# A change to a kernel

A Trainium2 kernel in Tile. Each change is traced through the code before it is run; then its result is given, and at the end why.

## The inputs

From the reference program:

~~~python
D_MODEL = 2048
BATCH = 1
SEQ = 512
DEPTH = 1
CTX_LEN = 256
GRID_W = 64
D_MIX = D_MODEL
S5_WIDTH = D_MIX // 2
S5_GROUP = 16
S5_GROUPS = S5_WIDTH // S5_GROUP
S5_STATE = 64
DN_WIDTH = D_MIX - S5_WIDTH
DN_HEAD_DIM = 128
DN_HEADS = DN_WIDTH // DN_HEAD_DIM
DN_CONV = 5
DN_CHUNK = 64
N_IN = S5_WIDTH + 4 * DN_WIDTH + 4 * DN_HEADS
N_EXPERTS = 16
EXPERT_FF = D_MODEL // 2
EC_CAPACITY_FACTOR = 2
DEEPNORM_ALPHA = (2 * DEPTH) ** 0.25
DEEPNORM_BETA = (8 * DEPTH) ** -0.25
LN_EPS = 1e-5
RMS_EPS = 1e-6
kernel_name = "hybrid_s5_gdn_ec_dit_trunk"
_first_inputs = setup_inputs
_narrow_inputs = setup_inputs
~~~

The reference program's inputs, by name, type and shape:

~~~text
x: float32 [1, 512, 2048]
c: float32 [1, 2048]
ctx: float32 [1, 256, 2048]
c_ctx: float32 [2048]
ada_w: float32 [1, 2048, 12288]
ada_b: float32 [1, 12288]
w_in: float32 [1, 2048, 5152]
w_out: float32 [1, 2048, 2048]
s5_lam_re: float32 [1, 2, 64, 64]
s5_lam_im: float32 [1, 2, 64, 64]
s5_log_step: float32 [1, 2, 64]
s5_b_re: float32 [1, 2, 64, 64, 16]
s5_b_im: float32 [1, 2, 64, 64, 16]
s5_c_re: float32 [1, 2, 64, 16, 64]
s5_c_im: float32 [1, 2, 64, 16, 64]
s5_d: float32 [1, 1024]
s5_glu_w: float32 [1, 1024, 1024]
s5_glu_b: float32 [1, 1024]
dn_conv_w: float32 [1, 5, 3072]
dn_a_log: float32 [1, 2, 8]
dn_dt_bias: float32 [1, 2, 8]
dn_norm_w: float32 [1, 128]
ln1_g: float32 [1, 2048]
ln1_b: float32 [1, 2048]
ln2_g: float32 [1, 2048]
ln2_b: float32 [1, 2048]
router_w: float32 [1, 2048, 16]
exp_w1: float32 [1, 16, 2048, 1024]
exp_w3: float32 [1, 16, 2048, 1024]
exp_w2: float32 [1, 16, 1024, 2048]
~~~

## The kernel

This version passes the check below. Parts that the changes do not touch are left out, as marked.

~~~python
import itertools, math
PR=[12, 12, 5, 10, 3]
from contextlib import ExitStack
import numpy as np
import concourse.bass as bass
import concourse.tile as tile
from concourse import mybir
from concourse.masks import make_identity
F32 = mybir.dt.float32
F32R = mybir.dt.float32r
I32 = mybir.dt.int32
AF = mybir.ActivationFunctionType
# ... lines 13 to 17 left out
D = 2048
# ... lines 19 to 22 left out
KT = D // 128
# ... lines 24 to 35 left out
def mp(K, shape=(128, 4, 128), tag="mp"):
    return K.ps.tile(list(shape), F32, name=tag, tag=tag, bufs=K.banks[tag])
def pp(K, n=512):
    t = K.ps.tile([128, 512], F32, name="pp", tag="pp", bufs=K.banks["pp"])
    return t[:, :n]
def rsqrt(K, pool, y, x, shape, tag="rs"):
# ... lines 42 to 51 left out
def exp_acc(K, pool, y, x, shape, tag="xa"):
# ... lines 53 to 77 left out
def constants(K):
    nc = K.nc
    cp = K.const
    K.ident = cp.tile([128, 128], F32, name="ident")
    make_identity(nc, K.ident)
    with K.tc.tile_pool(name="ctmp", bufs=1) as tp:
# ... lines 84 to 86 left out
        K.sel32 = cp.tile([128, 32], F32, name="sel32")
        nc.vector.tensor_scalar(K.sel32, i2, 0.0, None, op0=ALU.is_equal)
        K.sel16 = K.sel32[:, 0:16]
# ... lines 90 to 92 left out
        K.eye16 = cp.tile([128, 16], F32, name="eye16")
        nc.vector.tensor_scalar(K.eye16, i16, 0.0, None, op0=ALU.is_equal)
# ... lines 95 to 97 left out
        K.par = cp.tile([128, 2], F32, name="par")
        nc.vector.tensor_scalar(K.par[:, 0:1], t, 0.0, None, op0=ALU.is_equal)
        nc.vector.tensor_scalar(K.par[:, 1:2], t, 16.0, None, op0=ALU.is_equal)
        K.i16 = cp.tile([96, 16, 16], F32, name="i16")
        g = tp.tile([96, 16, 16], I32, name="tg")
        nc.gpsimd.iota(g, pattern=[[1, 16], [-1, 16]], base=0, channel_multiplier=0)
        nc.vector.tensor_scalar(K.i16, g, 0.0, None, op0=ALU.is_equal)
    K.half = cp.tile([128, 2], F32, name="half")
    nc.gpsimd.memset(K.half, 0.0)
    nc.gpsimd.memset(K.half[0:64, 0:1], 1.0)
    nc.gpsimd.memset(K.half[64:128, 1:2], 1.0)
# ... lines 109 to 115 left out
    K.cT = K.const.tile([128, KT, 32], F32, name="cT", tag="cT")
# ... lines 117 to 129 left out
    K.cols = K.const.tile([128, 128], F32, name="cols")
# ... lines 131 to 142 left out
    K.glub = K.const.tile([128, 8], F32, name="glub")
    nc.scalar.activation(K.glub, pc[:, 0:8], AF.Copy, scale=0.5)
    K.nw = K.const.tile([128, 1], F32, name="nw")
# ... lines 146 to 148 left out
    K.cw = K.const.tile([128, 5, 24], F32, name="cw")
# ... lines 150 to 152 left out
    K.gbias = K.const.tile([64, 1], F32, name="gbias")
    K.nega = K.const.tile([64, 1], F32, name="nega")
# ... lines 155 to 160 left out
    exp_acc(K, p0, K.nega, al, [64, 1], tag="na")
    nc.vector.tensor_scalar(K.nega, K.nega, -1.0, None, op0=MUL)
def ada_chunk(K, I, pool, c0, nk=8, bufs=2):
# ... lines 164 to 166 left out
    for k0 in range(0, KT, nk):
        aw = pool.tile([128, nk, 512], F32, name="aw", tag="aw", bufs=bufs)
        nc.sync.dma_start(aw, ap(src, c0 + k0 * 128 * 6 * D, [[6 * D, 128], [128 * 6 * D, nk], [1, 512]]))
# ... lines 170 to 181 left out
def ada_cols(K, I, pool, c0, dst, m, **kw):
# ... lines 183 to 188 left out
    yield from ()
def ada_vec(K, I, pool, c0, dst, m, nk, bufs):
# ... lines 191 to 193 left out
    for k0 in range(0, KT, nk):
        aw = pool.tile([128, nk, 512], F32, name="aw", tag="aw", bufs=bufs)
        nc.sync.dma_start(aw, ap(I["ada_w"], c0 + k0 * 128 * 6 * D, [[6 * D, 128], [128 * 6 * D, nk], [1, 512]]))
# ... lines 197 to 202 left out
        if AVY:
            yield
# ... lines 205 to 213 left out
def ada_pair(K, I, pool, c0, dst, n):
# ... lines 215 to 219 left out
    for k0 in range(0, KT, nk):
        aw = pool.tile([128, 512 * AWK[1]], F32, name="aw", bufs=AWB)[:, 0:2 * w * nk].rearrange("p (k s c) -> p k s c", k=nk, s=2)
        for s in range(2):
            nc.sync.dma_start(aw[:, :, s], ap(src, (1 - s) * D + c0 + k0 * 128 * 6 * D, [[6 * D, 128], [128 * 6 * D, nk], [1, w]]))
# ... lines 224 to 233 left out
def phase_in(K, I, accp, keep):
# ... lines 235 to 239 left out
    with K.tc.tile_pool(name="p0", bufs=1) as p0:
# ... lines 241 to 246 left out
        def columns(xt, k0, n, load):
            c0 = 128 * (k0 % 4)
            if load:
                for b in range(4):
                    nc.sync.dma_start(xt[:, b, c0:c0 + load], ap(I["x"], 16 * b * D + 128 * k0, [[D, 16], [64 * D, 8], [1, load]]))
                nc.sync.dma_start(xt[:, 4:6, c0:c0 + load], ap(I["ctx"], 128 * k0, [[D, 128], [128 * D, 2], [1, load]]))
# ... lines 253 to 263 left out
        for k0, n in steps:
# ... lines 265 to 309 left out
def split_w(K, src, off, pitch, nk, M=128, pool=None):
# ... lines 311 to 325 left out
def proj_steps(K, I, c0, ctx, S):
    S.pl = pp(K)
    S.pc = pp(K, NC) if ctx else None
    for k0 in range(0, KT, K.wk):
# ... lines 330 to 335 left out
        yield
def proj(K, I, c0, ctx):
    S = Ctx()
# ... lines 339 to 341 left out
def proj_store(K, I, which, h):
    nc = K.nc
    ctx = which in (1, 2)
    S = Ctx()
    yield from proj_steps(K, I, 1024 + 1024 * which + 128 * h, ctx, S)
# ... lines 347 to 375 left out
    K.tm = K.gtp.tile([128, 6, 128], F32, name="tm")
# ... lines 377 to 398 left out
        V.tensor_scalar(q, q, K.nega, None, op0=MUL)
# ... lines 400 to 407 left out
    K.neg = K.gtp.tile([128, 6, 64], F32, name="neg")
# ... lines 409 to 424 left out
    K.ZW = []
    for i in range(2):
        K.ZW.append((K.dn.tile([128, 12, 128], F32, name=f"zw{i}"), K.dn.tile([128, 6, 64], F32, name=f"xt{i}")))
    K.M32 = K.dn.tile([128, 12, 32], F32, name="m32")
# ... lines 429 to 434 left out
def dn_front(K, h, S):
# ... lines 436 to 442 left out
    yield
    gc = [tm[:, :, 32 * d + h] for d in range(2)]
    be = [tm[:, :, 64 + 32 * d + h] for d in range(2)]
    S.kd = dn.tile([128, 2, 6], F32, name="kd", bufs=3)
    S.gl = dn.tile([128, 2, 6], F32, name="gl", bufs=3)
    dts = []
    for d in range(2):
# ... lines 450 to 459 left out
        G.affine_select(dt, dt, pattern=[[0, 6], [1, 128]], compare_op=ALU.is_ge, fill=-1e30, base=0, channel_multiplier=-1)
# ... lines 461 to 464 left out
    yield
    ss = dn.tile([128, 10], F32, name="ss")
    S.rn = rn = dn.tile([128, 10], F32, name="rn", bufs=3)
    S.kn = kn = dn.tile([128, 6, 128], F32, name="kn", bufs=3)
    for a, n in HALVES:
# ... lines 470 to 475 left out
        yield
    S.qT = qT = dn.tile([128, NL], F32, name="qT", bufs=2)
    conv_silu(K, h, [(rawq[:, :NL], 0, NL)], qT, rawq, V)
    yield
# ... lines 480 to 487 left out
    yield
    S.kT = kT = dn.tile([128, NT], F32, name="kT", bufs=1)
    for a, n in HALVES:
# ... lines 491 to 494 left out
        yield
    S.U = U = dn.tile([128, 12, 128], F32, name="U", bufs=2)
    for a, n in HALVES:
# ... lines 498 to 506 left out
        yield
    us = K.us[h % 2]
    nc.sync.dma_start(ap(us, 0, [[128, 128], [UP, 12], [1, 128]]), U)
    S.Ub = dn.tile([96, 16, 16], F32, name="Ub", tag="dO", bufs=2)
    nc.sync.dma_start(S.Ub, ap(us, 0, [[UP // 8, 96], [128, 16], [1, 16]]))
    S.qk = qk = dn.tile([128, 2, 4, 128], F32, name="qk", bufs=2)
    dq = qk[:, 1]
    G.tensor_tensor(dq, gb[:, 0:4], bc(gc[1][:, 0:4][:, :, None], [128, 4, 128]), op=SUB)
    G.affine_select(dq, dq, pattern=[[0, 4], [-1, 128]], compare_op=ALU.is_ge, fill=-1e30, base=0, channel_multiplier=1)
# ... lines 516 to 522 left out
    yield
def dn_values(K, h, S):
# ... lines 525 to 532 left out
    yield
    S.qd = []
# ... lines 535 to 538 left out
    yield
    S.vt = vt = dn.tile([128, 6, 128], F32, name="vt", bufs=2)
    for a, n in HALVES:
# ... lines 542 to 545 left out
        yield
def dn_inverse(K, h, S):
# ... lines 548 to 556 left out
    for m in range(15, 0, -1):
# ... lines 558 to 560 left out
        if m % 5 == 0:
            yield
# ... lines 563 to 568 left out
    for pr in range(2):
# ... lines 570 to 579 left out
    yield
# ... lines 581 to 584 left out
    yield
# ... lines 586 to 597 left out
    yield
# ... lines 599 to 606 left out
    yield
# ... lines 608 to 626 left out
    yield
# ... lines 628 to 635 left out
    yield
# ... lines 637 to 643 left out
    yield
def dn_scan(K, h, S):
# ... lines 646 to 652 left out
    S.po = po = mp(K, tag="po")
# ... lines 654 to 667 left out
    yield
    first = True
    for i in range(6):
        for d in range(2):
# ... lines 672 to 694 left out
            yield
    yield from dn_finish(K, h, S)
def dn_finish(K, h, S):
# ... lines 698 to 707 left out
    yield
# ... lines 709 to 718 left out
    rsqrt(K, dn, f, so, [128, 4], tag="ro")
    V.tensor_tensor(f, f, sc, op=MUL)
    on = S.qk[:, 0]
# ... lines 722 to 725 left out
    S.zs = zs
    if h + 8 < PARTS[-1][0]:
        nc.sync.dma_start(K.dnd[h], zs)
    yield
def chain(*gens):
    for g in gens:
        yield from g
def merge(*parts):
    live = [[g, n, 0] for g, n in parts]
    while live:
        e = min(live, key=lambda x: x[2] / x[1])
        e[2] += 1
        try:
            next(e[0])
# ... lines 740 to 911 left out
def s5_lags(K, sp, bt, pO, bb, cT):
# ... lines 913 to 919 left out
    for i in range(2):
# ... lines 921 to 923 left out
        for d in range(2):
            A.activation(Bz[:, :, :, :, d], b4, AF.Copy, scale=K.half[:, 1 - d:2 - d])
# ... lines 926 to 946 left out
    K.ds5 = sp.tile([128, 16], F32, name="ds5")
# ... lines 948 to 952 left out
        pr = bc(pw[:, :, 0, g:g + 4].rearrange("p j g -> p g j")[:, :, :, None], sh)
# ... lines 954 to 961 left out
def s5_states(K, sp, VT):
# ... lines 963 to 965 left out
    for q in range(32):
# ... lines 967 to 991 left out
        yield
# ... lines 993 to 1024 left out
        py = mp(K, (128, 4, 64))
# ... lines 1026 to 1040 left out
    K.nc.gpsimd.tensor_tensor(lo, src, hi.bitcast(F32), op=SUB)
# ... lines 1042 to 1066 left out
def s5_glu(K, I, pool):
# ... lines 1068 to 1076 left out
    yield
    for m in range(8):
        pz = pp(K)
        for k0 in range(0, 8, 4):
# ... lines 1081 to 1090 left out
        yield
def mix_tiles(K, I, k0, n, hi, lo):
    c = max(1, 4 // n)
    for m0 in range(0, KT, c):
        wh, wl = split_w(K, I["w_out"], 128 * m0 + k0 * 128 * D, D, n, M=128 * c)
        for j in range(c):
# ... lines 1097 to 1100 left out
            yield m0 + j, pz
def mix_parts(K, I, gp, parts):
    nc = K.nc
    V, A = nc.vector, nc.scalar
    for k0, n in parts:
# ... lines 1106 to 1109 left out
        for m, pz in mix_tiles(K, I, k0, n, hi, lo):
# ... lines 1111 to 1119 left out
            yield
def ada_rest(K, I):
    nc = K.nc
    cols = [K.const.tile([128, KT, 1], F32, name=f"ada{s}") for s in range(2, 6)]
    K.g1, K.sh2, K.sc2, K.g2 = cols
    for s, dst in zip(range(2, 6), cols):
        for ch in range(4):
            f = ada_vec if 4 * (s - 2) + ch in AV else ada_cols
            yield from f(K, I, K.ada, s * D + ch * 512, dst[:, 4 * ch:4 * ch + 4], 1, nk=K.nka[0], bufs=K.nka[1])
            yield
    nc.vector.tensor_scalar(K.sc2, K.sc2, 1.0, None, op0=ADD)
    yield
# ... lines 1132 to 1135 left out
    K.A = K.const.tile([128, KT], F32, name="colA")
    K.B = K.const.tile([128, KT], F32, name="colB")
# ... lines 1138 to 1140 left out
    K.wr_ = pool.tile([128, KT, 32], F32, name="wrt")
    r = K.const.tile([128, 512], F32, name="rt", tag="cT")
    K.sW, K.aff, K.slot = (r[:, o:o + n * NE].rearrange("p (a e) -> p a e", e=NE) for o, n in ((0, 2), (32, 4), (96, 4)))
    K.iota64 = r[:, 160:224]
# ... lines 1145 to 1163 left out
    K.ln2 = r[:, 224:256].rearrange("p (a k) -> p a k", a=2)
# ... lines 1165 to 1188 left out
    K.mv = p3.tile([128, 4, 2], F32, name="mv")
# ... lines 1190 to 1192 left out
    K.rstd = p3.tile([128, 4], F32, name="rstd")
# ... lines 1194 to 1212 left out
    V.tensor_tensor(l, pl, l, op=SUB)
    V.tensor_tensor(l, l, bc(K.rstd[:, :, None], sh), op=MUL)
    V.tensor_tensor(l, l, bc(K.sW[:, 1:2, :], sh), op=ADD)
    mx = p3.tile([128, 4], F32, name="lmx")
    V.tensor_reduce(mx, l, axis=AX.X, op=ALU.max)
    V.tensor_tensor(l, l, bc(mx[:, :, None], sh), op=SUB)
    e = p3.tile(sh, F32, name="lex")
    exp_acc(K, p3, e, l, sh)
    V.tensor_reduce(mx, e, axis=AX.X, op=ADD)
    V.reciprocal(mx, mx)
    V.tensor_tensor(K.aff, e, bc(mx[:, :, None], sh), op=MUL)
    pt = mp(K, (NE, 4, 128))
    for b in range(4):
        T.transpose(pt[:, b], K.aff[:, b], K.ident)
    w = p3.tile([NE, NL], F32, name="wk", tag="yT", bufs=3)
    V.tensor_copy(w.rearrange("e (r w) -> e w r", r=8), pt.rearrange("e b (w r) -> e (b w) r", r=8))
    m8 = p3.tile([NE, 8], F32, name="m8", bufs=2)
    for i in range(8):
        V.max(out=m8, in_=w)
        V.match_replace(out=w, in_to_replace=m8, in_values=w, imm_value=-1.0)
    s = p3.tile([NE, NL], F32, name="sl", tag="yT", bufs=3)
    c = p3.tile([NE, NL], F32, name="cu", tag="yT", bufs=3)
    sl = p3.tile([NE, NL], F32, name="slt", tag="yT", bufs=3)
    one = p3.tile([NE, 1], F32, name="one16")
    nc.gpsimd.memset(one, 1.0)
    V.tensor_scalar(s, w, 0.0, None, op0=ALU.is_lt)
    V.tensor_tensor_scan(c, bc(one, [NE, NL]), s, 0.0, op0=MUL, op1=ADD)
    V.tensor_tensor(c, c, s, op=MUL)
    V.tensor_scalar(sl.rearrange("e (w r) -> e r w", r=8), c.rearrange("e (r w) -> e r w", r=8), -1.0, None, op0=ADD)
    pt = mp(K, (128, 4, NE))
    for b in range(4):
        T.transpose(pt[:, b], sl[:, 128 * b:128 * b + 128], K.ident[:NE, :NE])
    V.tensor_copy(K.slot, pt)
def gather(K, pr, ep, S):
    nc = K.nc
    V, A, T = nc.vector, nc.scalar, nc.tensor
    oh = ep.tile([128, 4, 2, 64], F32, name="oh")
    for a in range(2):
        V.tensor_tensor(oh[:, :, a], bc(K.iota64[:, None, :], [128, 4, 64]), bc(K.slot[:, :, 2 * pr + a:2 * pr + a + 1], [128, 4, 64]), op=ALU.is_equal)
    S.oh = ohf = oh.rearrange("p b a s -> p b (a s)")
    S.selT = ep.tile([128, KT, 128], F32, name="selT")
    for q in range(4):
        pg = pp(K).rearrange("p (a b) -> p a b", a=4)
        for j in range(4):
            k = 4 * q + j
            for b in range(4):
                T.matmul(pg[:, j], K.y[:, k, b], ohf[:, b], start=(b == 0), stop=(b == 3))
        for j in range(4):
            k = 4 * q + j
            A.activation(S.selT[:, k], pg[:, j], AF.Identity, scale=K.A[:, k:k + 1], bias=K.B[:, k:k + 1])
        yield
def load(K, shape, src, gate=None, n=None):
    if gate is None and K.pre:
        return K.pre.pop(0)
    i, K.nw_ = K.nw_, K.nw_ + 1
    if 0 <= i - K.nws < NWX:
        t = K.wy.tile(shape, F32, name=f"wy{i}")
    else:
        t = K.ws.tile(shape, F32, name="ws", tag="ws", bufs=K.nws)
    if gate is not None:
        K.nc.gpsimd.tensor_copy(t[:, 0, 0:1], gate)
    t = t[:, :n]
    K.nc.sync.dma_start(t, src)
    return t
def load_in(K, I, pr, k0, w, a, gate=None):
    return load(K, [128, 2, FF], ap(I[("exp_w1", "exp_w3")[w]], (2 * pr + a) * D * FF + k0 * 128 * FF, [[FF, 128], [128 * FF, 2], [1, FF]]), gate)
def begin(K, I, gates):
    n = len(K.pre)
    for i, g in enumerate(gates, n):
        K.pre.append(load_in(K, I, 0, 2 * (i // 4), i // 2 % 2, i % 2, g))
def slots(K, pr, S):
    V, A, T = K.nc.vector, K.nc.scalar, K.nc.tensor
    S.G = K.ep2.tile([128, NL], F32R, name="G")
    pg = pp(K)
    for b in range(4):
        T.transpose(pg[:, 128 * b:128 * b + 128], S.oh[:, b], K.ident)
    A.copy(S.G, pg)
    pg = pp(K, 2)
    for b in range(4):
        T.matmul(pg, S.oh[:, b], K.aff[:, b, 2 * pr:2 * pr + 2], start=(b == 0), stop=(b == 3))
# ... lines 1293 to 1299 stand in the diff
        ws = {}
        for w in range(2):
# ... lines 1302 to 1307 stand in the diff
                    for a in range(2):
                        T.matmul(acc4[2 * w + c][64 * a:64 * a + 64], S.selT[:, k, 64 * a:64 * a + 64], ws[w, a][:, kk, 512 * c:512 * c + 512],
                                 start=(k == 0), stop=(k == KT - 1), tile_position=(0, 64 * a))
        if k0 + 2 < KT:
            fill(k0 // 2 + 1)
def hidden(K, S, fill):
    nc = K.nc
    V, A, T = nc.vector, nc.scalar, nc.tensor
    acc4 = S.acc4
    hid = K.ep2.tile([128, 2, 512], F32, name="hid", tag="row", bufs=2)
    for c in range(2):
        A.activation(hid[:, c], acc4[c], AF.Tanh, scale=0.5)
        V.scalar_tensor_tensor(hid[:, c], hid[:, c], 1.0, acc4[c], op0=ADD, op1=MUL)
        V.scalar_tensor_tensor(hid[:, c], hid[:, c], 0.5, acc4[2 + c], op0=MUL, op1=MUL)
    fill()
    S.hT = K.ep2.tile([128, 8, 128], F32, name="hT")
    for c in range(2):
        pt = pp(K).rearrange("p (a b) -> p a b", a=4)
        for j in range(4):
            T.transpose(pt[:, j], hid[:, c, 128 * j:128 * j + 128], K.ident)
        A.copy(S.hT[:, 4 * c:4 * c + 4], pt)
def load_out(K, I, pr, a, f, n, c0, w):
    return load(K, [128, n, w], ap(I["exp_w2"], (2 * pr + a) * D * FF + f * 128 * D + c0, [[D, 128], [128 * D, n], [1, w]]))
def expert_out(K, I, pr, S, fill):
    T = K.nc.tensor
    step = 0
    for h in range(2):
        acc = [mp(K, (128, 512)) for _ in range(2)]
        for f0 in range(0, 8, 2):
            ws = [load_out(K, I, pr, a, f0, 2, 1024 * h, 1024) for a in range(2)]
            for f in range(2):
                for c in range(2):
                    for a in range(2):
                        T.matmul(acc[c][64 * a:64 * a + 64], S.hT[:, f0 + f, 64 * a:64 * a + 64], ws[a][:, f, 512 * c:512 * c + 512],
                                 start=(f0 + f == 0), stop=(f0 + f == 7), tile_position=(0, 64 * a))
            step += 1
            if step < 8:
                fill(step)
        for c in range(2):
            gated(K, S, 2 * h + c, acc[c])
    fill(8)
def expert_last(K, I, pr, S):
    T = K.nc.tensor
    acc = [mp(K, (128, 512)) for _ in range(2)]
    for f0 in range(0, 8, 2):
        ws = [load_out(K, I, pr, a, f0, 2, 0, 1024) for a in range(2)]
        for f in range(2):
            for c in range(2):
                for a in range(2):
                    T.matmul(acc[c][64 * a:64 * a + 64], S.hT[:, f0 + f, 64 * a:64 * a + 64], ws[a][:, f, 512 * c:512 * c + 512],
                             start=(f0 + f == 0), stop=(f0 + f == 7), tile_position=(0, 64 * a))
    for c in range(2):
        gated(K, S, c, acc[c])
    step = 0
    finish_rows(K)
    K.fin = []
    for c in range(2, 4):
        acc = mp(K, (128, 512))
        for f0, n in ((0, 4), (4, 4)) if c == 2 else ((0, 4), (4, 2), (6, 2)):
            ws = [load_out(K, I, pr, a, f0, n, 512 * c, 512) for a in range(2)]
            for f in range(n):
                for a in range(2):
                    T.matmul(acc[64 * a:64 * a + 64], S.hT[:, f0 + f, 64 * a:64 * a + 64], ws[a][:, f], start=(f0 + f == 0), stop=(f0 + f == 7),
                             tile_position=(0, 64 * a))
            if step < 3:
                scatter_chunk(K, S, step)
            for b in ((0,), (1, 2), (3,), ())[min(step, 3)]:
                fin = mp(K, (128, 512), "po") if b == 0 else pp(K) if b == 3 else mp(K, (128, 512))
                T.matmul(fin, K.ident, K.acc[:, b, 1536:2048], start=True, stop=False)
                K.fin.append(fin)
            step += 1
        gated(K, S, c, acc, c == 3)
    scatter_chunk(K, S, 3, True)
def gated(K, S, c, acc, end=False):
    nc = K.nc
    t = K.ep2.tile([128, 2, 512], F32R, name="yp", tag="row", bufs=2)
    y = K.ep2.tile([128, 512], F32, name="ypf")
    nc.vector.scalar_tensor_tensor(y, acc, S.gc, K.g2r[:, 512 * c:512 * c + 512], op0=MUL, op1=MUL)
    nc.scalar.copy(t[:, 0], y)
    (nc.vector if end else nc.gpsimd).tensor_tensor(t[:, 1], y, t[:, 0].bitcast(F32), op=SUB)
    S.yp[c] = t
def scatter_chunk(K, S, c, end=False):
    s = slice(512 * c, 512 * c + 512)
    t = S.yp.pop(c)
    for b in range(4):
        ps = K.fin[b] if end else pp(K)
        for i in range(2):
            K.nc.tensor.matmul(ps, S.G[:, 128 * b:128 * b + 128], t[:, i], start=not end and i == 0, stop=i == 1)
        if not end:
            K.nc.vector.tensor_tensor(K.acc[:, b, s], K.acc[:, b, s], ps, op=ADD)
        if K.st2 is not None:
            K.nc.vector.bn_stats(K.st2[:, b, c], ps if end else K.acc[:, b, s])
            if not end:
                K.nc.gpsimd.tensor_tensor(K.acc[:, b, s], K.acc[:, b, s], K.lg2[:, s], op=MUL)
def on_rows(K, dst, cols, scale=1.0, n=4):
    for q in range(n):
        pt = pp(K)
        for j in range(4):
            K.nc.tensor.transpose(pt[:, 128 * j:128 * j + 128], bc(cols[:, 4 * q + j:4 * q + j + 1], [128, 128]), K.ident)
        K.nc.scalar.activation(dst[:, 512 * q:512 * q + 512], pt, AF.Copy, scale=scale)
# ... lines 1408 to 1413 stand in the diff
        lg = pool.tile([128, 8, 128], F32, name="ln1g", tag="row", bufs=2)
        on_rows(K, lg.rearrange("p k c -> p (k c)"), K.cols[:, 96 + 8 * h:104 + 8 * h], ALPHA, 2)
        s = slice(1024 * h, 1024 * h + 1024)
# ... lines 1417 to 1425 stand in the diff
    G = nc.gpsimd
    t = K.yh("ln2", F32).rearrange("p (a q) n -> p a (q n)", a=4)
    K.lg2, K.x6 = t[:, 0], t[0:6, 1]
    for i, nm in enumerate(("ln2_g",) * 4 + ("ln2_b",) * 2):
        nc.sync.dma_start(K.x6[i:i + 1], I[nm][None, :])
    i6 = t[0:6, 2, 40:41].bitcast(I32)
    K.s6 = t[0:6, 2, 32:34]
    G.iota(i6, pattern=[[0, 1]], base=0, channel_multiplier=1)
    nc.vector.tensor_single_scalar(i6, i6, 1, op=ALU.bitwise_and)
    nc.vector.tensor_scalar(K.s6[:, 0:1], i6, 1.0, None, op0=MUL)
    nc.vector.tensor_scalar(K.s6[:, 1:2], i6, -2.0, 1.0, op0=MUL, op1=ADD)
    K.n6 = t[:, 2, 0:24].rearrange("p (b r) -> p b r", b=4)
    G.memset(K.n6, 1.0)
    on_rows(K, K.lg2, K.ln2[:, 0])
def finish_rows(K):
    nc = K.nc
    K.row6 = K.ws.tile([128, D], F32R, name="row6", tag="ws", bufs=K.nws)[0:6]
    nc.scalar.copy(K.row6, K.x6)
    nc.gpsimd.tensor_scalar(K.x6, K.x6, K.s6[:, 0:1], 1.0, op0=MUL, op1=MUL)
    nc.vector.scalar_tensor_tensor(K.row6, K.row6.bitcast(F32), K.s6[:, 1:2], K.x6, op0=MUL, op1=ADD)
def finish(K, I, O, ep):
    nc = K.nc
    V, A, T = nc.vector, nc.scalar, nc.tensor
    mv = ep.tile([128, 4, 2], F32, name="mv2")
    for b in range(4):
        V.bn_aggr(mv[:, b], K.st2[:, b].rearrange("p a b -> p (a b)"))
    ve = ep.tile([128, 4], F32, name="ve2")
    rs = ep.tile([128, 4], F32, name="rs2")
    V.tensor_scalar(ve, mv[:, :, 1], 1e-5, None, op0=ADD)
    rsqrt(K, ep, rs, ve, [128, 4])
    nm = ep.tile([128, 4], F32, name="nm2")
    nh = ep.tile([128, 4], F32R, name="nh2", tag="ve2")
    V.scalar_tensor_tensor(nm, mv[:, :, 0], -1.0, rs, op0=MUL, op1=MUL)
    V.tensor_copy(nh, nm)
    V.tensor_copy(K.n6[:, :, 0:2], bc(nh.bitcast(F32)[:, :, None], [128, 4, 2]))
    V.tensor_tensor(K.n6[:, :, 2:4], bc(nm[:, :, None], [128, 4, 2]), bc(nh.bitcast(F32)[:, :, None], [128, 4, 2]), op=SUB)
    pt = mp(K)
    for b in range(4):
        T.transpose(pt[0:6, b, :], K.n6[:, b], K.ident)
    l6 = K.ep2.tile([128, 4, 128], F32R, name="l6", tag="ypf")[0:6]
    A.copy(l6, pt[0:6])
    s = slice(1536, 2048)
    for b in range(4):
        V.scalar_tensor_tensor(K.acc[:, b, s], K.fin[b], rs[:, b:b + 1], K.lg2[:, s], op0=MUL, op1=MUL)
    for b in range(4):
        for h in range(2):
            for c in (2 * h, 2 * h + 1):
                s = slice(512 * c, 512 * c + 512)
                x = K.acc[:, b, s]
                ps = pp(K) if c % 2 else mp(K, (128, 512))
                T.matmul(ps, l6[:, b], K.row6[:, s], start=True, stop=True)
                if c == 3:
                    V.tensor_tensor(x, x, ps, op=ADD)
                elif c == 0 and b:
                    w = ep.tile([128, 512], F32, name="w6", tag="oh")
                    A.activation(x, x, AF.Copy, scale=rs[:, b:b + 1])
                    A.copy(w, ps)
                    nc.gpsimd.tensor_tensor(x, x, w, op=ADD)
                else:
                    V.scalar_tensor_tensor(x, x, rs[:, b:b + 1], ps, op0=MUL, op1=ADD)
            s = slice(1024 * h, 1024 * h + 1024)
            nc.sync.dma_start(ap(O, 16 * b * D + 1024 * h, [[D, 16], [64 * D, 8], [1, 1024]]), K.acc[:, b, s])
def hybrid_trunk_kernel(tc, I, O):
    nc = tc.nc
    K = Ctx()
    K.nc, K.tc = nc, tc
    with ExitStack() as es:
        P = lambda *a, **k: es.enter_context(tc.tile_pool(*a, **k))
        K.const = P(name="const", bufs=1)
        pss = ExitStack()
        K.ps = pss.enter_context(tc.tile_pool(name="psp", bufs=1, space=PSUM))
        K.adb = "pp"
        K.banks = dict(mp=1, pp=1, early=4, tr=2)
        dr = P(name="dr", bufs=1, space=DRAM)
        K.xTd = dr.tile([128, KT, NL], F32, name="xTd")
        K.gsc = dr.tile([64, NT], F32, name="gsc")
        K.pab = dr.tile([128, NT], F32, name="pab")
        K.us = [dr.tile([12 * UP], F32, name=f"us{i}") for i in range(2)]
        K.z16 = [[dr.tile([96, 256], F32, name=f"z16{i}{w}") for w in range(2)] for i in range(2)]
        K.dnd = dr.tile([8, 128, NL], F32, name="dnd")
        K.pj = [dr.tile([128, NT], F32, name=f"pj{i}") for i in range(32)]
        K.us5 = dr.tile([G5, 16, 8, 96], F32, name="us5")
        K.tp = dr.tile([4, 8, 16, 2, 128], F32, name="tp5")
        K.tb = dr.tile([16, 16, 4, 2, 128], F32, name="tb5")
        K.cl = [dr.tile([128, 8, 2, 128], F32, name=f"cl5{i}") for i in range(8)]
        K.lmd = dr.tile([128, 256], F32, name="lmd")
        K.k2 = dr.tile([G5, 16, 2, 9, 16], F32, name="k2")
        K.gd = dr.tile([8, 128, NL], F32, name="gd")
        K.s5d = dr.tile([8, 128, NL], F32, name="s5d")
        K.yd = dr.tile([G5, 16, 8, 64], F32, name="yd")
# ... lines 1516 to 1519 left out
        K.yh = lambda name, dt=F32R: yhp.tile([128, KT, NL], dt, name=name, tag="yh")
        ws = es.enter_context(ExitStack())
        K.wp = ws.enter_context(right("w"))
        K.nsp, K.sv = 0, SV[0]
        K.wb, K.wk = (2,2), 4
        hl, hc, us, mos, adas, vk, vh = (ExitStack() for _ in range(7))
        hinl = hl.enter_context(right("hinl"))
        K.up = us.enter_context(right("u"))
        hinc = hc.enter_context(right("hinc"))
        K.hin = [(K.yh("hi"), hinl.tile([128, KT, NL], F32R, name="lo")),
                 tuple(hinc.tile([128, KT, NC], F32R, name=w) for w in ("hic", "loc"))]
# ... lines 1531 to 1537 left out
        K.wx = None
# ... lines 1539 to 1543 left out
        K.wx = wxs.enter_context(right("wx"))
        pss.close()
        K.ps = pss.enter_context(tc.tile_pool(name="psx", bufs=1, space=PSUM, reuse_waits="tile"))
        K.adb = "ada"
        K.sv = SV[1]
        K.banks = dict(mp=4, pp=3, ada=1)
        ada = ada_rest(K, I)
        K.nka = NKB
        with right("ada1") as K.ada:
            for _ in range(NN[0]):
                next(ada)
            with left("s5par") as base:
                with left("s5tmp") as tmp:
                    pars = s5_prep(K, I, base, tmp, *par)
                for _ in range(NN[1]):
                    next(ada)
# ... lines 1560 to 1564 left out
                for _ in range(NN[2]):
                    next(ada)
                for _ in range(NN[3]):
                    next(ada)
# ... lines 1569 to 1573 left out
            with left("s5a") as t:
                st = s5_states(K, t, VT)
                for i, (_, n, _) in enumerate(CHAINS):
                    for _ in range(n // 2):
                        next(st)
# ... lines 1579 to 1585 left out
            with left("s5b") as t2:
                s5_outputs(K, t2, VT, Y)
        vh.close()
        K.gtp = vk.enter_context(left("gtp"))
        with left("glu") as gp:
            s5_gelu(K, gp)
            gates(K, gp)
        for h in range(8):
            merge((proj_store(K, I, 1, h), 1))
            merge((proj_store(K, I, 2, h), 1))
        for w, h in PRE:
            merge((proj_store(K, I, w, h), 1))
        wxs.close()
        hc.close()
        pss.close()
        K.ps = pss.enter_context(tc.tile_pool(name="psy", bufs=1, space=PSUM, reuse_waits="tile"))
        K.banks = dict(zip(('front','inv','scan0','scan1','po','pp','ada'), [1, 1, 1, 1, 1, 2, 1]))
        with left("dn") as K.dn:
            K.dnb = 2
            dn_persist(K)
            K.wx = K.dn
            K.sv = SV[2]
            Sh = [Ctx() for _ in range(8)]
            todo = REST
            for t in range(10):
                run = []
                if 0 <= t - 2 < 8:
                    run.append((dn_scan(K, t - 2, Sh[t - 2]), PR[0]))
                if 0 <= t - 1 < 8:
                    run.append((dn_inverse(K, t - 1, Sh[t - 1]), PR[1]))
                    run.append((dn_values(K, t - 1, Sh[t - 1]), PR[2]))
                if t < 8:
                    run.append((dn_front(K, t, Sh[t]), PR[3]))
                if todo:
                    now, todo = todo[:4], todo[4:]
                    run.append((chain(*(proj_store(K, I, w, h) for w, h in now)), PR[4] * len(now)))
                elif K.hin:
                    K.hin = None
                    us.close()
                    hl.close()
                    K.mo = mos.enter_context(right("mo"))
                    gp = mos.enter_context(right("mix"))
                    ad = adas.enter_context(right("ada2"))
                merge(*run)
            K.ada = ad
            K.nka = NKA
            merge((ada, (17 - NA) * AR), (chain(s5_glu(K, I, gp), mix_parts(K, I, gp, PARTS[:2])), 42))
            adas.close()
            zp = mos.enter_context(right("zp"))
            router_prep(K, I, zp)
            K.opz = operand(zp, PARTS[-1][1], "z")
            merge((mix_parts(K, I, gp, PARTS[2:-1]), 17))
            for i, k in enumerate(range(PARTS[-1][0], 16)):
                split_op(K, K.opz[0][:, i], K.opz[1][:, i], Sh[k - 8].zs)
        K.wx = None
        vk.close()
        pss.close()
        K.ps = P(name="psz", bufs=1, space=PSUM, reuse_waits="tile")
        K.banks = dict(mp=4, pp=3, po=1)
        K.nws = NWS
        K.ws = P(name="ws", bufs=1, reuse_waits="tile")
        with tc.tile_pool(name="p3", bufs=1, reuse_waits="tile") as p3:
            i64 = p3.tile([128, 64], I32, name="i64")
            nc.gpsimd.iota(i64, pattern=[[1, 64]], base=0, channel_multiplier=0)
            nc.vector.tensor_copy(K.iota64, i64)
            K.pre, K.nw_ = [], 0
            begin(K, I, [K.Y[:, 15 - (NG - 1 - i) * YS, 0:1] for i in range(NG)])
            plog = mixer_out(K, I, p3)
            mos.close()
            ws.close()
            wy = ExitStack()
            K.wy = wy.enter_context(right("wy"))
            route(K, plog, p3)
        with tc.tile_pool(name="ep", bufs=1, reuse_waits="tile") as ep, ExitStack() as e2s:
            es.enter_context(tc.manual_schedule(engines={mybir.EngineType.PE}))
            K.st2 = None
            S = [Ctx() for _ in range(8)]
            nxt = gather(K, 0, ep, S[0])
            next(nxt)
            for pr in range(8):
# ... lines 1666 to 1684 stand in the diff
                    K.st2 = ep.tile([128, 4, 4, 6], F32, name="st2")
                    expert_last(K, I, pr, S[pr])
                    break
# ... lines 1688 to 1696 stand in the diff
                            scatter_chunk(K, S[pr], c)
                            next(nxt)
                expert_out(K, I, pr, S[pr], fill_out)
            finish(K, I, O, ep)
_INS = ["x", "c", "ctx", "c_ctx", "ada_w", "ada_b", "w_in", "w_out", "s5_lam_re", "s5_lam_im", "s5_log_step",
        "s5_b_re", "s5_b_im", "s5_c_re", "s5_c_im", "s5_d", "s5_glu_w", "s5_glu_b", "dn_conv_w", "dn_a_log",
        "dn_dt_bias", "dn_norm_w", "ln1_g", "ln1_b", "ln2_g", "ln2_b", "router_w", "exp_w1", "exp_w3", "exp_w2"]
_WHOLE = ("x", "c", "ctx", "c_ctx")
_OUTS = [((1, NL, D), "float32")]
def kernel(**inputs):
    import concourse.bacc as _bacc
    from concourse.bass_utils import run_bass_kernel_spmd as _run
    nc = _bacc.Bacc("TRN2", target_bir_lowering=False, num_devices=1)
    arrays, I = {}, {}
    for name in _INS:
        a = np.ascontiguousarray(inputs[name])
        arrays[f"in_{name}_dram"] = a
        t = nc.dram_tensor(f"in_{name}_dram", a.shape, mybir.dt.from_np(a.dtype), kind="ExternalInput").ap()
        I[name] = t if name in _WHOLE else t[0]
    outs = []
    for i, (shape, dtype) in enumerate(_OUTS):
        outs.append(nc.dram_tensor(f"out_{i}_dram", shape, mybir.dt.from_np(np.dtype(dtype)), kind="ExternalOutput").ap())
    with tile.TileContext(nc, schedule_with_timeline_sim=True) as tc:
        hybrid_trunk_kernel(tc, I, outs[0])
    r = _run(nc, [arrays], core_ids=[0])
    return r.results[0]["out_0_dram"]
~~~

## The check

Each version is built for the chip and then run in the instruction-level simulator with its race detector on. The run must end, and the outputs must be finite and agree with the reference within bounds. A version can fail by a data race, a semaphore race, a deadlock, NaN or inf, wrong values, a read of memory that it has not written, or a refusal by the build. The simulator fills memory that was never written with NaN and refuses most reads of bytes that still belong to an earlier tile. Tile gives a tile its slot at its first write; tiles of one tag take their slots in the order in which the code first writes them, while other ready work may be reordered; a deadlock over slots is found when the kernel is built.

## Change 1, to the kernel above

~~~diff
--- before.py
+++ after.py
@@ -1293,7 +1293,7 @@
     S.gc = K.ep2.tile([128, 1], F32, name="gc", bufs=2)
     for a in range(2):
         V.tensor_copy(S.gc[64 * a:64 * a + 64], pg[64 * a:64 * a + 64, a:a + 1])
-def expert_in(K, I, pr, S, fill):
+def expert_in(K, I, pr, S, fill, half=lambda step: None):
     T = K.nc.tensor
     S.acc4 = acc4 = [mp(K, (128, 512)) for _ in range(4)]
     for k0 in range(0, KT, 2):
@@ -1302,6 +1302,8 @@
             for a in range(2):
                 ws[w, a] = load_in(K, I, pr, k0, w, a)
         for w in range(2):
+            if w:
+                half(k0 // 2)
             for kk in range(2):
                 k = k0 + kk
                 for c in range(2):
@@ -1408,6 +1410,9 @@
 def acc_start(K, I, pool):
     nc = K.nc
     K.acc = pool.tile([128, 4, D], F32, name="acc")
+    K.g2r = pool.tile([128, D], F32, name="g2r", tag="g2r")
+    on_rows(K, K.g2r, K.g2[:, :, 0])
+    yield
     lb = K.ws.tile([128, 2, FF], F32, name="ln1b", tag="ws", bufs=K.nws).rearrange("p a b -> p (a b)")
     on_rows(K, lb, K.cols[:, 112:128], ALPHA)
     for h in range(2):
@@ -1417,9 +1422,6 @@
         for b in range(4):
             nc.vector.tensor_tensor(K.acc[:, b, s].rearrange("p (k c) -> p k c", k=8), K.y[:, 8 * h:8 * h + 8, b], lg, op=MUL)
             (nc.vector if b % 2 else nc.gpsimd).tensor_tensor(K.acc[:, b, s], K.acc[:, b, s], lb[:, s], op=ADD)
-    yield
-    K.g2r = pool.tile([128, D], F32, name="g2r", tag="g2r")
-    on_rows(K, K.g2r, K.g2[:, :, 0])
     yield
 def finish_prep(K, I, ep):
     nc = K.nc
@@ -1666,19 +1668,17 @@
                 S[pr].yp = {}
                 def fill_in(step):
                     if pr == 0:
-                        if step in (1, 3, 5):
-                            next(nxt)
-                    elif step == 2:
+                        return
+                    if step == 2:
                         scatter_chunk(K, S[pr - 1], 2)
                         slots(K, pr, S[pr])
                         scatter_chunk(K, S[pr - 1], 3)
                     elif pr == 7 and step == 4:
                         finish_prep(K, I, ep)
-                expert_in(K, I, pr, S[pr], fill_in)
+                expert_in(K, I, pr, S[pr], fill_in, lambda step: next(nxt) if pr == 0 and step in (1, 3, 5) else None)
                 if pr == 0:
                     wy.close()
                     K.ep2 = e2s.enter_context(right("ep2"))
-                    slots(K, pr, S[pr])
                 nxt = gather(K, pr + 1, ep, S[pr + 1]) if pr < 7 else iter(())
                 hidden(K, S[pr], lambda: next(nxt, None))
                 if pr == 7:
@@ -1688,9 +1688,14 @@
                 if pr == 0:
                     begun = acc_start(K, I, K.ep2)
                 def fill_out(step):
-                    if pr == 0 and step in (1, 2):
-                        next(begun)
-                    if step == 3:
+                    if pr == 0:
+                        if step == 1:
+                            slots(K, pr, S[pr])
+                        if step in (2, 4):
+                            next(begun)
+                        if step == 8:
+                            next(nxt)
+                    elif step == 3:
                         next(nxt)
                     if step == (8 if pr == 0 else 7):
                         for c in range(2):
~~~

### Trace

1. The hunks, in the diff's order.
 - `expert_in` gains a parameter `half`, with a default that does nothing.
 - `expert_in` calls `half(k0 // 2)` between the `w = 0` and `w = 1` matmuls.
 - `acc_start` writes `K.g2r` first and yields. The `lb`, `lg` and `K.acc` work then follows, up to a final yield.
 - The old `g2r` block at the end of `acc_start` goes.
 - `fill_in` returns at once for `pr == 0`. The `gather(0)` steps move into the `half` lambda, on tags `oh`, `selT` and `pp`.
 - `slots(K, pr, S[pr])` after `ep2` opens is removed for `pr == 0`. It touches `S.oh`, `G`, `gc` and `pp`.
 - `fill_out` for `pr == 0` now calls `slots` at step 1, `next(begun)` at steps 2 and 4, and `next(nxt)` at step 8.

2. Does the new place for the `gather(0)` steps still produce `selT` before it is read? One `next(nxt)` runs before the loop, so q = 0 fills k 0..3. The loop has k0 = 0, 2, ..., 14, which is steps 0..7, and step s reads `S.selT[:, k]` for k = 2s and 2s+1. `half(1)` runs q = 1 (k 4..7) inside step 1, and k = 4 is first read in step 2. `half(3)` runs q = 2 (k 8..11), first read in step 4. `half(5)` runs q = 3 (k 12..15), first read in step 6. Every column is written before its first reader. The lambda's `nxt` is still `gather(0)`, because the rebinding comes after `expert_in` returns.

3. Do the inserted matmuls disturb open accumulation groups? `acc4` holds four `mp` tiles and `banks` gives `mp=4, pp=3, po=1`, so `gather`'s `pg = pp(K)` is in another bank. The Trainium skill's PSUM page says that a starting matmul clears written bits only in its own bank and the quadrants it writes. The open `acc4` groups therefore keep theirs.

4. `acc_start` order. `expert_out` calls `fill(step)` for steps 1..7 and ends with `fill(8)`. Step 2 writes `K.g2r` and step 4 does the `lb` and `lg` work on `K.acc`. The first reader of `g2r` is `gated(K, S, 0, acc[0])`, after the h = 0 loop, and that loop ends with step 4. `S.gc` would be written at step 1, also ahead of `gated`. `scatter_chunk` for pair 0 comes at step 8, after `K.acc` is written. By program order these reads all have their writers.

5. Number of `gather(1)` steps. `hidden` calls `fill()` once, which is q = 0. `fill_out(8)` calls `next(nxt)` for q = 1, then the loop over c in 0, 1 calls `scatter_chunk` and `next(nxt)`, for q = 2 and 3. That makes four yields for four values of q, so no StopIteration arises.

6. The moved `slots` read of `S.oh`. `slots` has
 `T.transpose(pg[:, 128 * b:128 * b + 128], S.oh[:, b], K.ident)` and
 `T.matmul(pg, S.oh[:, b], K.aff[...], ...)`.
 `S.oh` comes from `oh = ep.tile([128, 4, 2, 64], F32, name="oh")`. The pool is `tc.tile_pool(name="ep", bufs=1, reuse_waits="tile")` and the call passes no `bufs`, so the tag `oh` has one slot of 4·2·64·4 = 2048 bytes per partition. Does a second `oh` get written between the first one's gather and the moved `slots`?

7. Running pair 0 by hand:
 (a) `gather(0)` writes oh0 into the single slot, and its last matmuls on oh0 are at `half(5)`.
 (b) `wy.close()` runs and `ep2` opens; `slots` is no longer called here.
 (c) `nxt = gather(K, 1, ep, S[1])`.
 (d) `hidden(K, S[0], lambda: next(nxt, None))` reaches `fill()`, which enters `gather(1)`. This writes oh1 with two `V.tensor_tensor(oh[:, :, a], ...)` and issues 4·4 = 16 matmuls reading `ohf[:, b]` of oh1.
 (e) `hidden` transposes into `S.hT`.
 (f) `expert_out` runs its f0 = 0 matmuls, then `fill_out(1)` calls `slots(K, 0, S[0])`, which reads oh0.
 So oh1 is first written at (d), while oh0 still has readers at (f).

8. Could the scheduler bring (f) ahead of (d)? oh1 takes the slot at its first write, which needs oh0 released, and a release depends on all accessors of the tile. Those include the four transposes and four matmuls of `slots(0)`, all on TensorE. The loop is preceded by `es.enter_context(tc.manual_schedule(engines={mybir.EngineType.PE}))`, so TensorE keeps the code's order. In that order the 16 matmuls of `gather(1)` stand before the `slots(0)` transposes. The waits form a cycle: the VectorE write of oh1 waits for the release of oh0; that release waits for `slots(0)` on TensorE; `slots(0)` stands behind the `gather(1)` matmuls; those matmuls wait for the VectorE write of oh1. Reordering on VectorE cannot break it, since the edge that blocks is TensorE's own order.

9. Might the two tiles have different slots? Both come from the same line with the same name and pool, and nothing gives `oh` a second buffer. `finish` also borrows the tag through `tag="oh"`, with an equal 2048 bytes and again no extra buffer. `reuse_waits="tile"` appears on pools whose tags have a single buffer; nothing printed makes it add slots.

10. For the other pairs the order holds. With `pr >= 1`, `fill_in(2)` calls `slots(K, pr, S[pr])` inside `expert_in`, before `nxt = gather(K, pr + 1, ...)` is created, so the old `oh` is finished before the new one is written. Before the change pair 0 had the same order, through the removed line ahead of `nxt`. Only pair 0 is inverted.

11. Remaining tags. `S.G` has one slot in `ep2`, first written at `fill_out(1)`, and the next `G` comes in pair 1's `fill_in(2)`. In the printed lines, pair 0's chunks 0 and 1 read it at step 8, and chunks 2 and 3 are split: `scatter_chunk(K, S[pr - 1], 2)` precedes `slots`, while `scatter_chunk(K, S[pr - 1], 3)` follows it. For the latter `S.G` of the earlier pair is read after `slots(pr)` has allocated a new `G`. The bare allocation `name="G"` shows no `bufs`, which would call for one slot.

12. Correction to step 11: the line `t = S.yp.pop(c)` and `S.G` there belong to the earlier pair, so the same question arises at every pair of the passing version. The order of that block is untouched by the change, and it adds nothing to the difference found here. The `oh` cycle does not depend on it.

13. Weighing. The `gather(0)` timing, the `acc_start` order and the step counts all hold. The `oh` inversion does not: a one-slot tag is given its second tile before the first tile's last readers, with TensorE held to code order. The cycle exists on every schedule and is met when slots are assigned in the build. No run would start, so wrong values or stale reads cannot come first. The forecast is a deadlock over the `oh` slot, found when the kernel is built.

Verdict before the run: it deadlocks (chance of passing: 4 in 100).

### Result

The version deadlocked.

~~~text
DeadlockException: Deadlock detected!
Tile ln2_20641 (needed by I-20642, InstDMACopy from kernel.py::1432) is waiting for a slot of tag 'yh' of pool 'yh' (bufs=1); all of that tag's slots are held by mixed_14768.
Tile oh_17115 (needed by I-17116, InstTensorTensor from kernel.py::1251) is waiting for a slot of tag 'oh' (without tag= or offset=, a tile's tag is its name) of pool 'ep' (bufs=1); all of that tag's slots are held by oh_16846.
If the tiles on a line above must be live at the same time, raise bufs= for their tag or give some of them another tag.
  line 1724, in kernel: with tile.TileContext(nc, schedule_with_timeline_sim=True) as tc:
~~~

## Trying a fix

Steps 6 to 8 found it: oh_17115 is pair 1's tile, oh_16846 pair 0's; ln2_20641, waiting on mixed_14768, is likely stuck behind. Pair 1's gather must begin after the moved `slots`; starting it at step 3 keeps that move and needs no second buffer.

~~~diff
--- before.py
+++ after.py
@@ -1681,5 +1681,5 @@
                     K.ep2 = e2s.enter_context(right("ep2"))
                 nxt = gather(K, pr + 1, ep, S[pr + 1]) if pr < 7 else iter(())
-                hidden(K, S[pr], lambda: next(nxt, None))
+                hidden(K, S[pr], lambda: next(nxt, None) if pr else None)
                 if pr == 7:
                     K.st2 = ep.tile([128, 4, 4, 6], F32, name="st2")
@@ -1694,5 +1694,5 @@
                         if step in (2, 4):
                             next(begun)
-                        if step == 8:
+                        if step in (3, 8):
                             next(nxt)
                     elif step == 3:
~~~

TensorE now meets the `slots` reads of pair 0's `oh` at step 1, ahead of every matmul on pair 1's `oh` from step 3, so the release no longer waits on its successor. The gather still gets four advances: step 3, step 8 and two in the chunk loop. No tile grows. The remaining risk is a second slot wait in the reordered `acc_start`, on `ws` or `row`, that the first deadlock hid; their printed orders show no cycle. Chance of passing: 88 in 100.

The patched version passed the check.

The run confirms that starting `gather(1)` after `slots` removes the deadlock and that no slot cycle remains in the moved `acc_start`; the patched version was not run on a chip. The patch cures the fault for the check. It takes `gather(1)`'s first quarter out of `hidden` in pair 0. Calling `slots` from `hidden`'s `fill()`, ahead of `next(nxt, None)`, is another place that was not tried. Neither hunk was tested alone.

## Why change 1 failed

The next tile of a single-slot tag can be written only after the last reader of the tile before it, so those reads must not stand behind work that needs the next tile, whether through an engine held to code order or through the order of first writes in another tag. The slot rule comes from the message, the order from the code. Before the change, pair 0's `slots` call stood ahead of `nxt = gather(K, pr + 1, ...)`, which kept that order.

On a chip. The build stops while the instructions are being ordered, so no program exists and nothing reaches a chip.

The trace in hindsight. Steps 6 to 8 decided it. That TensorE keeps code order rests on the reading of `manual_schedule`, which no printed text defines; the runs agree with it. Step 8 names only that edge, but the cycle does not need it: `gather(1)` and `slots(0)` both write tiles of tag `pp`, whose first writes keep the code's order, so the transposes of `slots(0)` stand behind the first matmuls of `gather(1)` in any case.

Step 9 is false in "pools whose tags have a single buffer": `psz` has `reuse_waits="tile"` with `mp=4` and `pp=3`, and tag `yT` of pool `p3` has `bufs=3`.

Steps 11 and 12 leave a doubt about `G`. The version before the change has the same order, and there it builds, as does the patched version. The copy into `G` waits for `scatter_chunk`'s matmuls, but the `slots` work on TensorE ahead of them does not read `G`, and with `pp=3` the `pg` tile that the copy still has to read leaves slots of tag `pp` for them, so no cycle follows.

That `ln2_20641` is only stuck behind the `oh` cycle was an inference. The patched version leaves `finish_prep` as it was and builds, which bears it out. That `mixed` is what `K.y` holds stays an inference, since its line is left out.

To carry over. When a call that reads a tile of a single-slot tag is moved later, check whether the next tile of that tag is first written before it, and whether an engine's code order or another tag's order of first writes holds the remaining reads behind work that needs the new tile.
